# A change to a kernel

A Trainium2 kernel in raw Bass. Each change is traced through the code before it is run; then its result is given, and at the end why.

## The inputs

From the reference program:

~~~python
D_MODEL = 1024
BATCH = 1
SEQ = 256
DEPTH = 2
GRID_W = 64
CTX_LEN = 256
EPS = 1e-6
ROPE_THETA = 10000.0
NEG = -1e30
HEAD_DIM = 64
BLOCK = 128
WINDOW = 128
FOURIER_DIM = D_MODEL // 2
FOURIER_GROUPS = 4
FOURIER_GROUP_DIM = FOURIER_DIM // FOURIER_GROUPS
WIN_HEADS = (D_MODEL // 2) // HEAD_DIM
WIN_KV_HEADS = WIN_HEADS // 4
MIX_IN_DIM = FOURIER_DIM + (WIN_HEADS + 2 * WIN_KV_HEADS) * HEAD_DIM
DIFF_HEADS = D_MODEL // (2 * HEAD_DIM)
FFN_DIM = 2816
N_EXPERTS = 8
TOP_K = 2
EXPERT_DIM = 7 * D_MODEL // 2
kernel_name = "hybrid_fourier_window_diffattn_moe_dit"
_drawn_inputs = setup_inputs
def setup_inputs(seed: int = 0) -> dict:
    key = jax.random.key(seed)
    ks = jax.random.split(key, 20)
    n_even = (DEPTH + 1) // 2
    n_odd = DEPTH // 2
    f32 = jnp.float32
    def w(k, shape, fan_in, gain=1.0):
        return jax.random.normal(k, shape, f32) * (gain * fan_in ** -0.5)
    return {
        "x": jax.random.normal(ks[0], (BATCH, SEQ, D_MODEL), f32),
        "c": jax.random.normal(ks[1], (BATCH, D_MODEL), f32),
        "ctx": jax.random.normal(ks[2], (BATCH, CTX_LEN, D_MODEL), f32),
        "c_ctx": jax.random.normal(ks[3], (D_MODEL,), f32),
        "ada_w": w(ks[4], (DEPTH, D_MODEL, 6 * D_MODEL), D_MODEL, 0.5),
        "ada_b": 0.01 * jax.random.normal(ks[5], (DEPTH, 6 * D_MODEL), f32),
        "norm_g": 1.0 + 0.01 * jax.random.normal(ks[6], (DEPTH, 4, D_MODEL), f32),
        "mix_in_w": w(ks[7], (n_even, D_MODEL, MIX_IN_DIM), D_MODEL),
        "mix_out_w": w(ks[8], (n_even, D_MODEL, D_MODEL), D_MODEL),
        "win_sink": 0.5 * jax.random.normal(ks[9], (n_even, WIN_HEADS), f32),
        "diff_qkv_w": w(ks[10], (n_odd, D_MODEL, 3 * D_MODEL), D_MODEL),
        "diff_out_w": w(ks[11], (n_odd, D_MODEL, D_MODEL), D_MODEL),
        "diff_lambda": 0.1 * jax.random.normal(ks[12], (n_odd, 4, HEAD_DIM), f32),
        "diff_subln_g": 1.0 + 0.01 * jax.random.normal(ks[13], (n_odd, 2 * HEAD_DIM), f32),
        "ffn_in_w": w(ks[14], (n_even, D_MODEL, 2 * FFN_DIM), D_MODEL),
        "ffn_out_w": w(ks[15], (n_even, FFN_DIM, D_MODEL), FFN_DIM),
        "router_w": w(ks[16], (n_odd, D_MODEL, N_EXPERTS), D_MODEL),
        "expert_in_w": w(ks[17], (n_odd, N_EXPERTS, D_MODEL, 2 * EXPERT_DIM), D_MODEL),
        "expert_out_w": w(ks[18], (n_odd, N_EXPERTS, EXPERT_DIM, D_MODEL), EXPERT_DIM),
    }
def setup_inputs(seed=0):
    import zlib
    import numpy as np
    out = dict(_drawn_inputs(seed))
    spreads = {}
    factors = {'norm_g': 3.357, 'win_sink': 64.0, 'diff_subln_g': 26.904}
    for name, (base, spread) in spreads.items():
        noise = np.random.default_rng([zlib.crc32(name.encode()), seed]).standard_normal(out[name].shape)
        drawn = base * np.exp(spread * noise) if base else spread * noise
        out[name] = __import__('jax').numpy.asarray(drawn.astype(out[name].dtype))
    for name, factor in factors.items():
        out[name] = (out[name] * factor).astype(out[name].dtype)
    return out
~~~

## The kernel

This version passes the check below. Parts that the changes do not touch are left out, as marked.

~~~python
from contextlib import ExitStack
import math
import numpy as np
import concourse.bass as bass
from concourse import mybir
F32 = mybir.dt.float32
F32R = mybir.dt.float32r
I32 = mybir.dt.int32
ACT = mybir.ActivationFunctionType
ALU = mybir.AluOpType
AX_X = mybir.AxisListType.X
P = 128
D = 1024
DK = D // P
SEQ = 256
TILES = 4
XT = 2
# ... lines 18 to 22 left out
NE = 8
ED = 3584
CAP = 96
GROUP = 32
SMALL = 64
SMALL_PLACES = (1, 4, 7)
N_SMALL = len(SMALL_PLACES)
STEPS = 4
WIDTH = [1024, 1024, 1024, 512]
ROUNDS = 3
RING0 = 17
RING = 14
SCALE = HD ** -0.5
LAM_INIT = 0.8 - 0.6 * math.exp(-0.3)
RAW = 6
SPL = 3
BLK = 2048
# ... lines 40 to 45 left out
B_MOE = B_DOUT + 4
GROUPS = 6
ADA_BLOCKS = GROUPS * DK
N_RAW = B_MOE + ADA_BLOCKS
def step_blocks(kind, s_, ahead=0):
    return [(kind, s_, b, ahead) for b in range(WIDTH[s_] // (128 if kind == "in" else 256))]
HEAD = step_blocks("in", 0)
LAST = []
for s_ in range(1, STEPS):
    LAST += step_blocks("in", s_) + step_blocks("out", s_ - 1)
CYCLE = LAST + step_blocks("in", 0, 1) + step_blocks("out", STEPS - 1)
LAST = LAST + step_blocks("out", STEPS - 1)
EB = len(CYCLE)
ROUND = HEAD + CYCLE * (NE - 1) + LAST
# ... lines 60 to 77 left out
    at = 2 * (i - 6) + place - 1
    return [PE_ADA + 16 + 2 * at + n for n in range(2)] if 0 <= at < 4 else []
SUM_AT = {(4, 6): 3, (6, 6): 4, (8, 7): 5}
U0 = 16
T0 = 32
C0 = 16
U1 = 16
T_ID, T_TRI, T_ROPE, T_DFT = 0, 128, 384, 576
# ... lines 86 to 116 left out
def backbone(nc, x, c, ctx_in, c_ctx, ada_w, ada_b, norm_g, mix_in_w, mix_out_w, win_sink, diff_qkv_w,
# ... lines 118 to 120 left out
    def sb(name, shape, dt=F32):
        return stack.enter_context(nc.sbuf_tensor(name, shape, dt))
    RES = sb("residual", [P, TILES, D])
    WRAW = sb("w_raw", [P, RAW, BLK])
    ID = sb("ident", [P, P])
    CST = sb("cond_stationary", [P, DK, 32])
    MROW = sb("mod_rows", [40, 2, P])
    COL = sb("mod_cols", [P, 40])
    ACOL = sb("scale_cols", [P, 2, DK])
# ... lines 130 to 135 left out
    RSTD = sb("rstd", [P, 16])
# ... lines 137 to 141 left out
    SUMS = sb("row_sums", [P, 4])
    RL = sb("row_recip", [P, 8])
    NRL = sb("row_recip_lam", [P, 4])
    LAM = sb("lam", [P, 4])
    GSUB = sb("subln_col", [P, 2])
    CNT = sb("overflow", [1, 1], I32)
    RANK = sb("ranks", [P, 4, NE])
    PAIR = sb("rank_pairs", [P, NE, NE])
    ORD = sb("order", [1, NE], I32)
# ... lines 151 to 156 stand in the diff
    CUR = sb("cur_pa", [P, 2, XT])
    def area(*specs):
        with ExitStack() as s:
            return [s.enter_context(nc.sbuf_tensor(n, sh, dt)) for n, sh, dt in specs]
    W0 = 2 * SPL * BLK + 8192
    WHI, WLO, HT, WORK, MODB, T2 = area(("w_hi", [P, SPL, BLK], F32R), ("w_lo", [P, SPL, BLK], F32R),
                                        ("h_t", [P, 2, DK, 512], F32R), ("work", [P, 12288], F32),
                                        ("mod_buf", [P, 1536], F32), ("tables", [P, 512], F32))
    _, ASP = area(("pad_a", [P, W0 + 12288], F32), ("act_split", [P, 2, 2, 512], F32R))
    _, ZT, P1, PT1 = area(("pad_z", [P, W0 - 8192], F32), ("z_t1", [P, 2, DK, 256], F32R), ("p1", [P, 4, 512], F32),
                          ("pt1", [P, 4, 256], F32))
    _, POST2 = area(("pad_p", [P, W0 - 4096], F32), ("post2", [P, 4, D], F32))
    (WMOE, HTE, YS, PTR, YACC, ONEHOT, SIL) = area(
        ("w_moe", [P, 2 * SPL, BLK], F32), ("h_te", [P, DK, CAP], F32), ("y_split", [P, 2, D], F32R),
        ("onehot_t", [P, 2 * P], F32R), ("y_acc", [P, XT, D], F32), ("onehot", [P, XT, CAP], F32),
# ... lines 172 to 178 stand in the diff
        return ASP[:, part, k, :] if k < 2 else HT[:, part, (k - 2) % 8, :]
    def work(off, *dims):
        n = int(np.prod(dims))
        v = WORK[:, off:off + n]
        if len(dims) == 1:
            return v
        names = "abcd"[:len(dims)]
        return v.rearrange(f"p ({' '.join(names)}) -> p {' '.join(names)}",
                           **{k: d for k, d in zip(names[1:], dims[1:])})
# ... lines 188 to 206 left out
    OA = work(10240, XT, D)
    ROT1 = MODB[:, 0:512]
    XN = {0: work(5120, TILES, D), 1: work(0, TILES, D), 2: work(4096, TILES, D)}
    TF = {0: work(0, 2, 512), 1: work(4096, 2, 512), 2: work(8192, 2, 512)}
    JUNK0 = work(1024, D)
    POST = {0: (work(5120, 2, D), work(7168, D), (work(8192, D), work(10240, D)), work(9216, D)),
# ... lines 213 to 219 stand in the diff
    MT = MODB[:, 0:1024].rearrange("p (g n) -> p g n", g=2)
    PT2 = PT1.rearrange("p a b -> p (a b)").rearrange("p (u c q) -> p u c q", u=2, c=4)
# ... lines 222 to 224 left out
    UPPER, ONES, IOTA, IOTA8 = TM[:, 0:P], TM[:, P:2 * P], TM[:, 2 * P:3 * P], TM[:, 3 * P:3 * P + 16]
    mod = nc.dram_tensor("mod_scratch", [2, 2, 6 * D], F32, kind="Internal").ap()
# ... lines 227 to 233 stand in the diff
    w_landed = [sem(f"w_landed{i}") for i in range(RING0)]
    hi_done = sem("hi_done")
# ... lines 236 to 241 left out
    tab_in = sem("tab_in")
    rope_in = sem("rope_in")
# ... lines 244 to 251 stand in the diff
    cond_tr = sem("cond_tr")
    cond_rdy = sem("cond_rdy")
# ... lines 254 to 259 left out
    cols_tr = sem("cols_tr")
# ... lines 261 to 277 left out
    post_done = sem("post_done")
    dve_chain = sem("dve_chain")
# ... lines 280 to 298 left out
    pv_done = sem("pv_done")
# ... lines 300 to 312 left out
    o_norm = sem("o_norm")
    o_tr = sem("o_tr")
# ... lines 315 to 320 stand in the diff
    e_ready = sem("e_ready")
    pos_rdy = sem("pos_rdy")
# ... lines 323 to 328 left out
    hte_ready = sem("hte_ready")
# ... lines 330 to 351 left out
    for n in range(2):
        blocks += cols512(mix_out_w[0], 0, 512 * n),
        src = mix_out_w[0, 512:1024, 512 * n:512 * n + 512].rearrange("(g j d) n -> g d j n", g=2, j=4)
# ... lines 355 to 371 left out
    raw_order = [("ada", a) for a in range(8)] + [("w", r) for r in range(5)]
# ... lines 373 to 378 left out
    for n, (kind, i) in enumerate(raw_order):
        s = n % RAW
        total[s] += 16 * (len(blocks[i]) if kind == "w" else 1)
        if kind == "w":
            slot_w[i], land_w[i] = s, total[s]
        else:
# ... lines 385 to 400 stand in the diff
        def count(top, size):
# ... lines 402 to 408 stand in the diff
        kind, s_ = ROUND[n][:2]
        w = ring(slot_of(rnd, n))
# ... lines 411 to 417 left out
    UNIT_BANK = {0: ((0, 1, 2, 3), (4, 5, 6, 7)), 1: ((0, 1, 2, 3), (4, 5, 6, 7)), 2: ((0, 1, 2, 3), (2, 3, 6, 7))}
    block = stack.enter_context(nc.Block())
    @block.sync
    def _(sp):
        sp.dma_start(MROW[0:8, 0, :], c[0].rearrange("(k p) -> k p", p=P)).then_inc(crow_in, 16)
        sp.dma_start(MROW[8:16, 0, :], c_ctx.rearrange("(k p) -> k p", p=P)).then_inc(crow_in, 16)
        sp.dma_start(ID[:], tables[:, T_ID:T_ID + P]).then_inc(crow_in, 16)
        for t in range(XT):
            sp.dma_start(RES[:, t, :], x[0, t * P:(t + 1) * P, :]).then_inc(x_in, 16)
        for n, (kind, i) in enumerate(raw_order):
            if n >= RAW:
                was, j = raw_order[n - RAW]
# ... lines 430 to 450 left out
        def fetch(rnd, e, n, order=None):
# ... lines 452 to 455 left out
            if kind == "out" and s_ < STEPS - 1:
                rows = expert_out_w[0, e, 1024 * s_ + 256 * b:1024 * s_ + 256 * b + 256, :]
                sp.dma_start(w, rows.rearrange("(p j) n -> p j n", j=2)).then_inc(done, 16)
            elif kind == "out":
                rows = expert_out_w[0, e, 1024 * s_ + 256 * b:1024 * s_ + 256 * b + 256, :]
                sp.dma_start(w, rows.rearrange("(j p) n -> p j n", p=P)).then_inc(done, 16)
            elif s_ < STEPS - 1:
                rows = expert_in_w[0, e, b * P:(b + 1) * P, :].rearrange("p (u n) -> p u n", u=2)
                sp.dma_start(w, rows[:, :, 1024 * s_:1024 * s_ + 1024]).then_inc(done, 16)
            else:
                for u in range(2):
                    rows = expert_in_w[0, e, 2 * b * P:(2 * b + 2) * P, ED * u + 1024 * s_:ED * u + ED]
                    sp.dma_start(w[:, :, u, :], rows.rearrange("(k p) n -> p k n", p=P)).then_inc(done, 16)
        def refill(rnd, e, n, turns=0):
            sp.wait_ge(used, moe_base(rnd) + turns * EB + max(n - RING + 1, 0))
            fetch(rnd, e, n)
        def experts(rnd):
# ... lines 473 to 485 stand in the diff
                for n in range(RING):
                    refill(rnd, 0, n)
            if rnd == 0:
                order = [0]
                for n in range(RING0, len(ROUND)):
                    if len(order) == 1 and ROUND[n][3]:
                        sp.wait_ge(order_rdy, 1)
                        order += [sp.value_load(ORD[0:1, j:j + 1], min_val=0, max_val=NE - 1) for j in RANK_AT[1:]]
                    sp.wait_ge(used, B_MOE + n - RING0 + 1)
# ... lines 495 to 506 left out
        with sp.If(more > 0):
            for rnd in range(1, ROUNDS):
                experts(rnd)
            sp.wait_ge(over_rdy, XT)
        sp.end_ifs()
        for t in range(XT):
            sp.wait_ge(fin_rdy, t + 1)
            sp.dma_start(out[0, t * P:(t + 1) * P, :], POST[3][2][t]).then_inc(out_done, 16)
        sp.wait_ge(out_done, 16 * XT)
    @block.gpsimd
    def _(pool):
        def bias(g):
            for c_ in range(4):
                at = 2048 * (g % 3) + 512 * c_
                src = ada_b[g // 3:g // 3 + 1, at:at + 512].broadcast_to([2, 512])
                pool.dma_start(MT[32 * c_:32 * c_ + 2, g % 2, :], src).then_inc(bias_in[g % 2], 16)
        def store(g):
            pool.wait_ge(ada_out, g + 1)
            for c_ in range(4):
                at = 2048 * (g % 3) + 512 * c_
# ... lines 527 to 549 stand in the diff
        bias(1)
        pool.wait_ge(row_tr, 1)
        bias(2)
        store(1)
        pool.wait_ge(mod_stored[1], 64)
        bias(3)
# ... lines 556 to 558 left out
        pool.wait_ge(pv_done, U0)
# ... lines 560 to 562 left out
        bias(5)
# ... lines 564 to 566 left out
        gate_rows(1)
        pool.wait_ge(used, B_QKV)
# ... lines 569 to 583 stand in the diff
        at = [0]
        def hi_upto(n):
            for b in range(at[0], min(n, B_MOE)):
                act.wait_ge(landed[slot_w[b]], land_w[b])
                if b >= SPL:
                    act.wait_ge(used, b - SPL + 1)
                act.activation(WHI[:, b % SPL, :], WRAW[:, slot_w[b], :], ACT.Copy).then_inc(hi_done, 1)
            at[0] = max(at[0], n)
        squared = [0]
        def sqrt(c0, n, count=D, of=None):
            act.wait_ge(*(of or (sq_done, squared[0])))
            act.activation(STD[:, c0:c0 + n], SS[:, c0:c0 + n], ACT.Sqrt, bias=EPSC[:],
                           scale=1.0 / count).then_inc(std_ready, 1)
        def square(src, junk, col):
            if squared[0]:
                act.wait_ge(sq_done, squared[0])
            squared[0] += 1
            act.activation(junk, src, ACT.Square, accum_out=SS[:, col:col + 1]).then_inc(sq_done, 1)
        def norm_hi(s, st, ahead=None):
# ... lines 603 to 664 left out
        at[0] = 1
# ... lines 666 to 804 left out
        for u in range(U1):
            p = u % 2
            act.wait_ge(p_tr, T0 + u + 1)
            if u >= 2:
                act.wait_ge(pv_done, U0 + u - 1)
            act.activation(PT2[:, p, :, :], ps[:, 4 + p, :].rearrange("p (c q) -> p c q", c=4),
                           ACT.Copy).then_inc(pt_even if p == 0 else pt_odd, 1)
# ... lines 812 to 819 left out
        output1(U1 - 1)
        sqrt(8, 8, 2 * HD, (o_raw, U1))
        act.wait_ge(lam_dve, 2)
        for b in range(4):
            act.wait_ge(o_tr, b + 1)
            act.activation(ZT[:, 0, 2 * b:2 * b + 2, :], ps[:, b, :].rearrange("p (h t) -> p h t", h=2), ACT.Copy,
# ... lines 826 to 856 stand in the diff
                J = STEPS * NE * rnd + e * STEPS
                h, q = WIDTH[s_] // 2, WIDTH[s_] // 4
# ... lines 859 to 868 left out
            def transposed(e, s_):
                J = STEPS * NE * rnd + e * STEPS
                act.wait_ge(tr_ready, J + (s_ + 1))
                if capacity(rnd, e) == SMALL:
                    n = 4 * P if s_ < STEPS - 1 else 2 * P
                    act.activation(ACTT[:, s_ % 2, 0:n], ps[:, 5, 0:n], ACT.Copy).then_inc(actt_ready, 1)
# ... lines 875 to 886 left out
            def cycle(e, last=False):
# ... lines 888 to 891 left out
                cap = capacity(rnd, e)
                act.activation(PTR[0:cap, :], ps[0:cap, 7, 0:2 * P], ACT.Copy).then_inc(pt_done, 1)
# ... lines 894 to 896 left out
                if not last:
                    hte(NE * rnd + e + 2, capacity(rnd, 0 if rnd else e + 1))
                transposed(e, 3)
# ... lines 900 to 906 stand in the diff
                    cycle(e)
            else:
# ... lines 909 to 916 left out
        act.wait_ge(hn_done, XT)
        act.activation(STD[:, 0:1], EPSC[:], ACT.Sqrt, bias=EPSC[:], scale=1.0 / D)
        def finish(rounds, sq, std):
            for t in range(XT):
# ... lines 921 to 923 left out
                act.activation(POST[3][3], YACC[:, t, :], ACT.Square, accum_out=SS[:, 4 + t:5 + t]).then_inc(sq, 1)
# ... lines 925 to 934 left out
    def _(pe):
        def mm(out_, l, r, first, last):
            return pe.matmul(out_, l, r, start=first, stop=last, skip_group_check=True)
# ... lines 938 to 969 left out
        def linear(b, src, streams, banks, before=None, done=None, between=None):
# ... lines 971 to 1166 left out
        for st in range(2):
# ... lines 1168 to 1222 left out
        for u in range(U1):
            p = u % 2
            if u < U1 - 2:
                pe.wait_ge(exps, U0 + u + 1)
                scores1(u + 2)
            pe.wait_ge(prob_scaled, U0 + u + 1)
# ... lines 1229 to 1235 left out
        values1(U1 - 1)
        pe.wait_ge(o_norm, 2)
        for b_ in range(4):
            for hh in range(2):
                for t in range(XT):
                    h = 2 * b_ + hh
# ... lines 1242 to 1270 stand in the diff
        def in_block(kk, w, width):
            h, q_ = width // 2, width // 4
            first, last = kk == 0, kk == DK - 1
# ... lines 1274 to 1282 left out
        def hidden(s_, m, j, tg):
            if s_ < STEPS - 1:
                x = 2 * m + j
                at = 128 * x + 32 * tg if m < 2 else 128 * (x - 4) + 96 if tg == 0 else \
                    128 * (4 + j) + 64 * (tg - 1) + 32 * (m - 2)
            else:
                x = 2 * m + j
                at = 128 * x + 32 * tg if m < 1 else 128 * (x - 2) + 96 if tg == 0 else \
                    256 + 64 * (tg - 1) + 32 * (x - 2)
            return ACTT[:, s_ % 2, at:at + GROUP]
        def out_block(s_, m, w):
            for j in range(2):
                first = s_ == 0 and m == 0 and j == 0
# ... lines 1296 to 1311 left out
        def small_out_block(s_, m, w):
            for j in range(2):
                first = s_ == 0 and m == 0 and j == 0
# ... lines 1315 to 1322 left out
        def experts(rnd):
# ... lines 1324 to 1378 left out
            def cycle(e, last=False):
                J = STEPS * NE * rnd + e * STEPS
                N = 9 * rnd + e
                at = len(ROUND) - len(LAST) if last else 8
                for n in range(at, len(ROUND) if last else 8 + EB):
# ... lines 1384 to 1396 left out
                    if kind == "out" and s_ < STEPS - 1 and b == 1:
                        pe.wait_ge(actt_ready, J + (s_ + 1))
                        if s_ == STEPS - 2 and not last:
                            pe.wait_ge(hte_ready, NE * rnd + e + 2)
                        transposes(e, s_ + 1)
                        if s_ == 0:
                            for t in range(XT):
                                cap = capacity(rnd, e)
                                ins = pe.transpose(ps[0:cap, 7, t * P:(t + 1) * P], ONEHOT[:, t, 0:cap], ID[:])
                            ins.then_inc(ptt_ready, 1)
                    if (kind, s_, b) == ("in", STEPS - 1, 3) and not last:
                        pe.wait_ge(actt_ready, J + STEPS - 1)
                        gather(NE * rnd + e + 2, capacity(rnd, 0 if rnd else e + 1))
# ... lines 1410 to 1417 stand in the diff
                    cycle(e)
            else:
# ... lines 1420 to 1433 left out
    def _(dve):
        at = [0]
        links = [0]
        def link(ins):
            links[0] += 1
            ins.then_inc(dve_chain, 1)
            dve.wait_ge(dve_chain, links[0])
# ... lines 1441 to 1446 left out
        event, squared, rstds = [0], [0], [0]
        def rstd(c0, n, count, lk=link, root=None):
            ms, std, y0, y1 = (v[:, c0:c0 + n] for v in (MS, STD, Y0, Y1))
            lk(dve.tensor_scalar(ms, SS[:, c0:c0 + n], -0.5 / count, -0.5 * EPS, ALU.mult, ALU.add))
            if root is None:
                event[0] += 1
            dve.wait_ge(*(root or (std_ready, event[0])))
            lk(dve.reciprocal(y0, std))
            if n == 1:
                lk(dve.scalar_tensor_tensor(out=y1, in0=y0, scalar=y0, in1=ms, op0=ALU.mult, op1=ALU.mult))
            else:
                lk(dve.tensor_tensor(y1, y0, y0, ALU.mult))
                lk(dve.tensor_tensor(y1, y1, ms, ALU.mult))
            lk(dve.scalar_tensor_tensor(out=RSTD[:, c0:c0 + n], in0=y1, scalar=1.5, in1=y0, op0=ALU.add, op1=ALU.mult))
        def wait_squares(n):
            squared[0] += n
            dve.wait_ge(sq_done, squared[0])
# ... lines 1464 to 1470 left out
        def modulate(s, st, mid=None, ahead=None):
# ... lines 1472 to 1493 left out
            for u in range(4):
# ... lines 1495 to 1509 left out
                elif u:
                    low(u - 1)
            if not mid:
# ... lines 1513 to 1532 stand in the diff
                                          in1=RES[:, t, :], op0=ALU.mult, op1=ALU.add))
            dve.sem_inc(post_done, 1)
        def boundary(p, first, count):
            s = p + 1
            lo_upto(first + 1)
            gates(p, count)
            for st in range(2):
                dve.wait_ge(prod_done, p + 1) if st == 0 else dve.wait_ge(used, first)
# ... lines 1541 to 1549 left out
                dve.sem_inc(rstd_ready, 1)
# ... lines 1551 to 1564 left out
        def rotate(dst, src, tile, heads, rot, end=None):
# ... lines 1566 to 1763 left out
        dve.wait_ge(o_raw, U1)
        sub_norm(1)
        lo_upto(B_DOUT + SPL)
        for b in range(4):
            dve.wait_ge(z_hi, 8 + U0 + b + 1)
            dve.scalar_tensor_tensor(out=ZT[:, 1, 2 * b:2 * b + 2, :],
                                     in0=ps[:, b, :].rearrange("p (h t) -> p h t", h=2), scalar=GSUB[:, 1:2],
                                     in1=ZT[:, 0, 2 * b:2 * b + 2, :].bitcast(F32), op0=ALU.mult,
# ... lines 1772 to 1798 stand in the diff
            link(dve.tensor_tensor(CD, EQ, io8, ALU.mult))
            link(dve.tensor_reduce(i_, CD, AX_X, ALU.min))
            link(dve.tensor_tensor(oh, io8, i_.broadcast_to(wide), ALU.is_equal))
        first_max(L, M1, I1, O1)
        link(dve.scalar_tensor_tensor(out=L2, in0=O1, scalar=NEG, in1=L, op0=ALU.mult, op1=ALU.add))
        first_max(L2, M2, I2, O2)
        link(dve.tensor_tensor(AS, O1, O2, ALU.add))
# ... lines 1806 to 1823 stand in the diff
            link(dve.scalar_tensor_tensor(out=key, in0=ps[:, 7, 16:24], scalar=float(NE), in1=IOTA8[:, 0:NE],
                                          op0=ALU.mult, op1=ALU.subtract))
            link(dve.tensor_scalar(key[:, 0:1], key[:, 0:1], 1e5, None, ALU.add))
            link(dve.tensor_tensor(PAIR[:], key.unsqueeze(1).broadcast_to(square_), key.unsqueeze(2).broadcast_to(square_),
                                   ALU.is_gt))
            link(dve.tensor_reduce(rank, PAIR[:], AX_X, ALU.add))
            link(dve.tensor_scalar(less, rank, NE - N_SMALL - 0.5, float(SMALL - CAP), ALU.is_gt, ALU.mult))
            link(dve.tensor_tensor(PAIR[:], rank.unsqueeze(1).broadcast_to(square_),
                                   IOTA[:, 0:NE].unsqueeze(2).broadcast_to(square_), ALU.is_equal))
            link(dve.tensor_tensor(PAIR[:], PAIR[:], IOTA[:, 0:NE].unsqueeze(1).broadcast_to(square_), ALU.mult))
            link(dve.tensor_reduce(key, PAIR[:], AX_X, ALU.add))
            link(dve.tensor_copy(ORD[:], key[0:1, :]))
            dve.sem_inc(order_rdy, 1)
        def overflow_flag():
            link(dve.tensor_tensor(RANK[:, 3, :], ps[:, 7, 16:24], RANK[:, 2, :], ALU.subtract))
            link(dve.tensor_reduce(GT[:, 0, :], RANK[:, 3, :], AX_X, ALU.max))
            link(dve.tensor_scalar(GT[:, 0, :], GT[:, 0, :], float(CAP), None, ALU.is_gt))
            link(dve.tensor_copy(CNT[0:1, 0:1], GT[0:1, 0, :]))
            dve.sem_inc(flag_rdy, 1)
        def experts(rnd):
            n0 = 9 * rnd
            def onehot(src, n, cap):
                dve.tensor_copy(CUR[:], src).then_inc(cur_done, 1)
# ... lines 1847 to 1858 left out
            def gate(n, e):
                dve.tensor_copy(GCUR[:], G9[:, :, bass.ds(e, 1)]).then_inc(gate_done, 1)
# ... lines 1861 to 1880 left out
            if rnd:
                dve.wait_ge(gather_rdy, NE * rnd)
                if rnd == 1:
                    less = RANK[:, 2, :].unsqueeze(2).broadcast_to([P, NE, XT])
                    dve.tensor_tensor(PA[:, 0:NE, 0, :], PA[:, 0:NE, 0, :], less, ALU.subtract).then_inc(caps_taken, 1)
                    dve.wait_ge(caps_taken, 1)
                dve.tensor_scalar(PA[:, :, 0, :], PA[:, :, 0, :], -float(CAP), None, ALU.add).then_inc(cur_done, 1)
                dve.wait_ge(cur_done, 9 * rnd)
# ... lines 1889 to 1896 stand in the diff
            if not rnd:
                order[1:NE] = [dve.value_load(ORD[0:1, j:j + 1], min_val=0, max_val=NE - 1) for j in RANK_AT[1:]]
            def cycle(e, last=False):
# ... lines 1900 to 1904 left out
                if not last:
                    at = order[e + 1] if rnd == 0 else e + 1
# ... lines 1907 to 1917 left out
            else:
                for e in range(NE - 1):
                    cycle(e)
                    if e == 1:
# ... lines 1922 to 1928 stand in the diff
                accumulate(n0 + NE, i, i)
            dve.wait_ge(acc_done, (n0 + 9) * 4 + 1)
        flag = []
        experts(0)
        def finish(lk, sq, std, rdy):
            gb, _, tmp, _ = POST[3]
# ... lines 1935 to 1938 left out
            for t in range(XT):
                dve.scalar_tensor_tensor(out=tmp[t], in0=tmp[t], scalar=RSTD[:, 4 + t:5 + t], in1=RES[:, t, :],
                                         op0=ALU.mult, op1=ALU.add).then_inc(rdy, 1)
# ... lines 1942 to 1976 left out
~~~

## The check

Each version is built for the chip and then run in the instruction-level simulator with its race detector on. The run must end, and the outputs must be finite and agree with the reference within bounds. A version can fail by a data race, a semaphore race, a deadlock, NaN or inf, wrong values, a read of memory that it has not written, or a refusal by the build. The simulator fills memory that was never written with NaN and refuses most reads of bytes that still belong to an earlier tile. The race detector takes semaphore waits and drains, with what follows from them, as order. Queue order serves between TensorE's matmuls and transposes, except in the row-tile case below; on another engine it does not order a compute instruction's write after an earlier compute instruction's read, whatever the distance. It also counts as data races, when nothing orders them, two engines on one PSUM bank and 32-partition quadrant, reads included; two matmuls from different row tiles of one tiling mode into one bank and quadrant; and two Pool instructions in which different Q7 cores both read or both write the same 16 partitions, the cores being counted from each operand's start partition. A wait on an engine's compute instruction covers its earlier compute instructions. Most reads of SBUF or PSUM bytes last written under another tensor's name are refused, padding included.

## Change 1, to the kernel above

~~~diff
--- before.py
+++ after.py
@@ -151,6 +151,10 @@
     ESUM = sb("sum_cols", [P, 64])
     RW = sb("router", [P, DK, NE])
     LG = sb("logits", [P, 10, XT, NE])
+    RPROD = sb("router_products", [P, DK, NE])
+    RBIAS = sb("router_bias", [P, 2, NE])
+    FOLD = sb("quarter_sum", [P, NE])
+    PART = sb("logit_parts", [P, XT, P])
     G9 = sb("gates", [P, XT, NE + 1])
     GCUR = sb("cur_gate", [P, XT, 1])
     PA = sb("pos_assign", [P, NE + 1, 2, XT])
@@ -172,7 +176,6 @@
         ("silu_g", [P, 768], F32))
     _, XW = area(("pad_x", [P, W0 - BLK], F32), ("w_extra", [P, BLK], F32))
     _, HN = area(("pad_b", [P, W0 + 12288], F32), ("h_nat", [P, XT, D], F32))
-    _, HTF = area(("pad_c", [P, W0 + 4096], F32), ("h_tf", [P, DK, 256], F32))
     TM = RES[:, 2, 0:400]
     ACTN = RES[:, 3, 0:768]
     def act_split(part, k):
@@ -213,7 +216,8 @@
             1: (work(0, 2, D), work(2048, D), (work(11264, D), work(10240, D)), work(3072, D)),
             2: (POST2[:, 0:1, :], POST2[:, 1, :], POST2[:, 2, :], POST2[:, 3, :]),
             3: (work(4096, 1, D), work(5120, D), (work(0, D), work(1024, D)), work(2048, D))}
-    SCB, SHB, NGB = work(0, D), work(1024, D), work(2048, D)
+    HTF = work(10240, DK, 256)
+    ARW = CST[:, :, 0:NE]
     ACTT = work(10240, 2, 768)
     SPARE = work(6144, 2, BLK)
     FREED = work(0, 2, BLK)
@@ -227,7 +231,7 @@
     ps = stack.enter_context(nc.psum_tensor("ps", [P, 8, 512], F32))
     def sem(name):
         return stack.enter_context(nc.semaphore(name))
-    rows_in = [sem(f"rows_in{i}") for i in range(3)]
+    rows_in = [sem(f"rows_in{i}") for i in range(4)]
     mod_stored = [sem(f"mod_stored{i}") for i in range(GROUPS)]
     bias_in = [sem(f"bias_in{i}") for i in range(2)]
     landed = [sem(f"landed{i}") for i in range(RAW)]
@@ -244,8 +248,8 @@
     crow_in = sem("crow_in")
     small_in = sem("small_in")
     gate_in = sem("gate_in")
+    last_gate_in = sem("last_gate_in")
     lam_in = sem("lam_in")
-    moe_in = sem("moe_in")
     tm_in = sem("tm_in")
     out_done = sem("out_done")
     crow_silu = sem("crow_silu")
@@ -315,6 +319,13 @@
     hn_done = sem("hn_done")
     h_tr = sem("h_tr")
     h_evac = sem("h_evac")
+    router_cols = sem("router_cols")
+    bias_rdy = sem("bias_rdy")
+    parts_rdy = sem("parts_rdy")
+    parts_evac = sem("parts_evac")
+    x_scaled = sem("x_scaled")
+    hte_first = sem("hte_first")
+    counts_rdy = sem("counts_rdy")
     logits_rdy = sem("logits_rdy")
     assign_rdy = sem("assign_rdy")
     d_ready = sem("d_ready")
@@ -385,16 +396,16 @@
             slot_a[i], land_a[i] = s, total[s]
     def moe_base(rnd):
         return B_MOE + NE * EB * rnd
+    LATER = [0, 1] + list(range(4, 4 + RAW + 2 * SPL))
+    assert len(LATER) == RING
     def slot_of(rnd, n):
-        return n % (RING if rnd else RING0)
+        return LATER[n % RING] if rnd else n % RING0
     def ring(r):
-        if r < 2:
-            return SPARE[:, r, :]
-        if r < 2 + RAW:
-            return WRAW[:, (N_RAW + r - 2) % RAW, :]
-        if r < RING:
-            return WMOE[:, r - 2 - RAW, :]
-        return XW[:] if r == RING else FREED[:, r - RING - 1, :]
+        if r < 4:
+            return SPARE[:, r, :] if r < 2 else FREED[:, r - 2, :]
+        if r < 4 + RAW:
+            return WRAW[:, (N_RAW + r - 4) % RAW, :]
+        return WMOE[:, r - 4 - RAW, :] if r < RING0 - 1 else XW[:]
     def moe_parts(n):
         return 2 if ROUND[n][:2] == ("in", STEPS - 1) else 1
     def moe_landed(rnd, e, n):
@@ -402,7 +413,7 @@
             return sum(16 * moe_parts(m) for m in range(n % size, top, size))
         if rnd == 0:
             return count(n + 1, RING0)
-        first = sum(16 * moe_parts(m) for m in range(n % RING, len(ROUND), RING0))
+        first = sum(16 * moe_parts(m) for m in range(slot_of(rnd, n), len(ROUND), RING0))
         return first + (rnd - 1) * count(len(ROUND), RING) + \
             e * (count(8 + 2 * EB, RING) - count(8 + EB, RING)) + count(n + 1, RING)
     def moe_view(rnd, n):
@@ -473,13 +484,15 @@
             if rnd == 0:
                 sp.wait_ge(scores, U0 + U1)
                 for n in range(RING0):
-                    if 2 <= n < 2 + RAW:
-                        was, j = raw_order[N_RAW - RAW + n - 2]
+                    if n == 2:
+                        sp.wait_ge(pv_done, U0 + U1)
+                    elif 4 <= n < 4 + RAW:
+                        was, j = raw_order[N_RAW - RAW + n - 4]
                         assert was == "w"
                         sp.wait_ge(lo_done, j + 1)
-                    elif n == 2 + RAW:
+                    elif n == 4 + RAW:
                         sp.wait_ge(used, B_MOE)
-                    elif n == RING:
+                    elif n == RING0 - 1:
                         sp.wait_ge(hn_done, XT)
                     fetch(0, 0, n)
             else:
@@ -527,23 +540,23 @@
                 pool.dma_start(mod[g // 3, :, at:at + 512],
                                MT[32 * c_:32 * c_ + 2, g % 2, :]).then_inc(mod_stored[g], 16)
         def mod_rows(s):
-            layer, piece, gi = [None, (0, 3, 2), (1, 0, 0)][s]
-            if s == 2:
-                pool.wait_ge(cols_tr, 1)
+            layer, piece, gi = [None, (0, 3, 2), (1, 0, 0), (1, 3, 2)][s]
+            if s >= 2:
+                pool.wait_ge(cols_tr, s - 1)
             src = norm_g[layer, gi].rearrange("(k p) -> k p", p=P)
             pool.dma_start(MROW[32:40, s % 2, :], src).then_inc(rows_in[s], 16)
-            for g in ((1, 2) if s == 1 else (3,)):
+            for g in [None, (1, 2), (3,), (4, 5)][s]:
                 pool.wait_ge(mod_stored[g], 64)
-            for st in range(2):
+            for st in range(2 if s < 3 else 1):
                 src = mod[layer, st, piece * D:(piece + 2) * D].rearrange("(k p) -> k p", p=P)
                 pool.dma_start(MROW[16 * st:16 * st + 16, s % 2, :], src).then_inc(rows_in[s], 16)
         def gate_rows(p):
             layer, piece, gi = [(0, 2, 1), (0, 5, 3), (1, 2, 1), (1, 5, 3)][p]
-            gb, ngb = POST[p][0], POST[p][1]
+            gb, ngb, rows = POST[p][0], POST[p][1], gate_in if p < 3 else last_gate_in
             for st in range(gb.shape[1]):
                 src = mod[layer, st:st + 1, piece * D:(piece + 1) * D]
-                pool.dma_start(gb[:, st, :], src.broadcast_to([P, D])).then_inc(gate_in, 16)
-            pool.dma_start(ngb, norm_g[layer, gi:gi + 1, :].broadcast_to([P, D])).then_inc(gate_in, 16)
+                pool.dma_start(gb[:, st, :], src.broadcast_to([P, D])).then_inc(rows, 16)
+            pool.dma_start(ngb, norm_g[layer, gi:gi + 1, :].broadcast_to([P, D])).then_inc(rows, 16)
         pool.dma_start(MROW[32:40, 0, :], norm_g[0, 0].rearrange("(k p) -> k p", p=P)).then_inc(rows_in[0], 16)
         pool.wait_ge(mt_zero, 1)
         bias(0)
@@ -569,15 +582,10 @@
         pool.dma_start(ROPE, tables[:, T_ROPE:T_ROPE + 192]).then_inc(rope_in, 16)
         lam_row = diff_lambda.rearrange("a b d -> a (b d)")
         pool.dma_start(T2[:, 0:256], lam_row.broadcast_to([P, 256])).then_inc(lam_in, 16)
-        for g in (4, 5):
-            pool.wait_ge(mod_stored[g], 64)
+        mod_rows(3)
         pool.wait_ge(pv_done, U0 + U1)
         gate_rows(2)
-        pool.dma_start(SCB, mod[1, 0:1, 4 * D:5 * D].broadcast_to([P, D])).then_inc(moe_in, 16)
-        pool.dma_start(SHB, mod[1, 0:1, 3 * D:4 * D].broadcast_to([P, D])).then_inc(moe_in, 16)
-        pool.dma_start(NGB, norm_g[1, 2:3, :].broadcast_to([P, D])).then_inc(moe_in, 16)
         pool.dma_start(TM, tables[:, T_MOE:T_MOE + 400]).then_inc(tm_in, 16)
-        pool.wait_ge(logits_rdy, 1)
         gate_rows(3)
     @block.scalar
     def _(act):
@@ -826,31 +834,39 @@
                            scale=GSUB[:, 1:2]).then_inc(z_hi, 1)
         hi_upto(B_DOUT + 2 + SPL)
         act.activation(STD[:, 12:13], EPSC[:], ACT.Sqrt)
+        def logit_parts(t):
+            act.wait_ge(parts_rdy, t + 1)
+            act.activation(PART[:, t, :], ps[:, 6, P * t:P * t + P], ACT.Copy).then_inc(parts_evac, 1)
         for t in range(XT):
             act.wait_ge(prod_done, 3) if t == 0 else act.wait_ge(used, B_MOE)
             square_products(2, (t,))
             sqrt(t, 1)
-        for t in range(XT):
+            if t == 1:
+                for b in range(2):
+                    act.wait_ge(h_tr, b + 1)
+                    act.activation(HTF[:, 4 * b:4 * b + 4, 0:P], ps[:, 4 + b, :].rearrange("p (k t) -> p k t", k=4),
+                                   ACT.Copy).then_inc(h_evac, 1)
+                logit_parts(0)
             act.wait_ge(post_done, 9 + t)
             square(RES[:, t, :], POST[2][3], 4 + t)
-        sqrt(4, 2)
-        for b in range(4):
-            act.wait_ge(h_tr, b + 1)
-            act.activation(HTF[:, 4 * (b % 2):4 * (b % 2) + 4, P * (b // 2):P * (b // 2) + P],
-                           ps[:, b, :].rearrange("p (k t) -> p k t", k=4), ACT.Copy).then_inc(h_evac, 1)
+            sqrt(4 + t, 1)
+        logit_parts(1)
+        act.wait_ge(x_scaled, 1)
+        for t in range(XT):
+            act.activation(HN[:, t, :], RES[:, t, :], ACT.Copy, scale=RSTD[:, 4 + t:5 + t]).then_inc(hn_done, 1)
         act.wait_ge(d_ready, 1)
         act.activation(LG[:, 9, :, 0:1], LG[:, 9, :, 1:2], ACT.Exp).then_inc(e_ready, 1)
         def experts(rnd):
             base = moe_base(rnd)
-            def hte(n, cap):
+            def hte(n, cap, first=False):
                 act.wait_ge(gather_rdy, n)
-                if cap == SMALL:
-                    act.activation(HTE[:, :, 0:SMALL], ps[:, 5, :].rearrange("p (k s) -> p k s", k=DK),
-                                   ACT.Copy).then_inc(hte_ready, 1)
-                    return
-                act.activation(HTE[:, 0:5, :], ps[:, 5, 0:5 * CAP].rearrange("p (k s) -> p k s", k=5), ACT.Copy)
-                act.activation(HTE[:, 5:8, :], ps[:, 6, 0:3 * CAP].rearrange("p (k s) -> p k s", k=3),
-                               ACT.Copy).then_inc(hte_ready, 1)
+                for k in range(DK):
+                    bank, at = (5, k) if k < 5 or cap == SMALL else (6, k - 5)
+                    ins = act.activation(HTE[:, k, 0:cap], ps[:, bank, at * cap:(at + 1) * cap], ACT.Identity,
+                                         bias=COL[:, k:k + 1], scale=ACOL[:, 0, k:k + 1])
+                    if first and k < DK - 1:
+                        ins.then_inc(hte_first, 1)
+                ins.then_inc(hte_ready, 1)
             def step_end(s_):
                 return 8 + max(n for n, x in enumerate(LAST) if x[:2] == ("in", s_)) + 1
             def silu(e, s_, ahead=0):
@@ -900,7 +916,7 @@
                 if not last:
                     silu(e + 1, 0, len(step_blocks("out", STEPS - 1)))
                 yhi(e, last)
-            hte(NE * rnd + 1, CAP)
+            hte(NE * rnd + 1, CAP, rnd == 0)
             silu(0, 0)
             if rnd:
                 with act.Fori(0, NE - 1) as e:
@@ -1242,29 +1258,44 @@
                     ins = pe.transpose(ps[:, b_, hh * 256 + t * P:hh * 256 + t * P + P],
                                        OA[:, t, h * P:(h + 1) * P], ID[:])
             ins.then_inc(o_tr, 1)
+        pe.wait_ge(rows_in[3], 32)
+        pe.transpose(ps[:, 7, 0:40], MROW[0:40, 1, :], ID[0:40, 0:40]).then_inc(cols_tr, 1)
         pe.wait_ge(z_lo, 12 + U0)
         linear(B_DOUT, ZT, [range(2)], range(0, 8, 2))
         linear(B_DOUT + 2, ZT, [(0,), (1,)], range(1, 8, 2), done=True)
-        pe.wait_ge(small_in, 32)
-        for t in range(XT):
-            pe.wait_ge(hn_done, t + 1)
+        def x_transposes(t, bank):
+            pe.wait_ge(post_done, 9 + t)
             for k in range(DK):
-                ins = pe.transpose(ps[:, 2 * t + k // 4, (k % 4) * P:(k % 4 + 1) * P],
-                                   HN[:, t, k * P:(k + 1) * P], ID[:])
+                ins = pe.transpose(ps[:, bank + k // 4, (k % 4) * P:(k % 4 + 1) * P], RES[:, t, k * P:(k + 1) * P], ID[:])
                 if k % 4 == 3:
                     ins.then_inc(h_tr, 1)
+        def router_parts(t):
             for k in range(DK):
-                pe.wait_ge(h_evac, 2 * t + k // 4 + 1)
-                ins = mm(ps[:, 4, t * NE:(t + 1) * NE], HTF[:, k, t * P:(t + 1) * P], RW[:, k, :], k == 0, k == DK - 1)
-        ins.then_inc(logits_rdy, 1)
+                if k % 4 == 0:
+                    pe.wait_ge(h_evac, 2 * t + k // 4 + 1)
+                q = GROUP * (k % 4)
+                ins = mm(ps[q:q + GROUP, 6, P * t:P * t + P], CST[:, k, :], HTF[:, k, P * t:P * t + P], k < 4, k >= 4)
+            ins.then_inc(parts_rdy, 1)
+        def fold(t):
+            pe.wait_ge(parts_evac, t + 1)
+            return mm(ps[:, 7, 64 + NE * t:64 + NE * t + NE], PART[:, t, :], FOLD[:], True, True)
+        pe.wait_ge(router_cols, 1)
+        pe.wait_ge(tm_in, 16)
+        mm(ps[:, 7, 96:96 + NE], ONES, RBIAS[:, 0, :], True, True).then_inc(bias_rdy, 1)
+        x_transposes(0, 4)
+        router_parts(0)
+        fold(0)
+        x_transposes(1, 0)
+        router_parts(1)
+        fold(1).then_inc(logits_rdy, 1)
         pe.wait_ge(assign_rdy, 1)
-        pe.wait_ge(tm_in, 16)
         A0, A1 = LG[:, 6, 0, :], LG[:, 6, 1, :]
         mm(ps[:, 7, 0:8], UPPER, A0, True, True)
-        mm(ps[:, 7, 8:16], ONES, A0, True, False)
-        mm(ps[:, 7, 8:16], UPPER, A1, False, True)
+        mm(ps[:, 7, 8:16], UPPER, A1, True, False)
+        mm(ps[:, 7, 8:16], ONES, A0, False, True).then_inc(pos_rdy, 1)
         mm(ps[:, 7, 16:24], ONES, A0, True, False)
-        mm(ps[:, 7, 16:24], ONES, A1, False, True).then_inc(pos_rdy, 1)
+        mm(ps[:, 7, 16:24], ONES, A1, False, True).then_inc(counts_rdy, 1)
+        pe.wait_ge(hn_done, XT)
         QUARTERS = [(1, 0), (1, 1), (2, 0), (2, 1)]
         def group(tg):
             return slice(GROUP * tg, GROUP * tg + GROUP)
@@ -1410,8 +1441,11 @@
             if rnd:
                 pe.wait_ge(acc_done, 36 * rnd + 1)
             gather(NE * rnd + 1, CAP)
-            pe.wait_ge(hte_ready, NE * rnd + 1)
+            if rnd:
+                pe.wait_ge(hte_ready, NE * rnd + 1)
             for n in range(8):
+                if rnd == 0:
+                    pe.wait_ge(*((hte_first, n + 1) if n < DK - 1 else (hte_ready, 1)))
                 product(0, n, STEPS * NE * rnd, CAP)
             if rnd:
                 with pe.Fori(0, NE - 1) as e:
@@ -1513,20 +1547,20 @@
                 low(3)
         def gates(p, count):
             gb, ngb = POST[p][0], POST[p][1]
-            dve.wait_ge(gate_in, count)
+            dve.wait_ge(gate_in if p < 3 else last_gate_in, count)
             for st in range(gb.shape[1]):
                 link(dve.tensor_tensor(gb[:, st, :], gb[:, st, :], ngb, ALU.mult))
         def gated(p, t):
             gb, _, tmp, _ = POST[p]
             return dve.tensor_tensor(tmp[t % 2].rearrange("p (a b) -> p a b", a=2), ps[:, 2 * t:2 * t + 2, :],
                                      gb[:, t // 2, :].rearrange("p (a b) -> p a b", a=2), ALU.mult)
-        def scaled_update(t):
+        def gated_product(t):
             gb, _, tmp, _ = POST[2]
-            link(dve.scalar_tensor_tensor(out=tmp.rearrange("p (a b) -> p a b", a=2), in0=ps[:, 2 * t:2 * t + 2, :],
-                                          scalar=RSTD[:, t:t + 1],
-                                          in1=gb[:, t // 2, :].rearrange("p (a b) -> p a b", a=2),
-                                          op0=ALU.mult, op1=ALU.mult))
-            link(dve.tensor_tensor(RES[:, t, :], RES[:, t, :], tmp, ALU.add))
+            link(dve.tensor_tensor(tmp.rearrange("p (a b) -> p a b", a=2), ps[:, 2 * t:2 * t + 2, :],
+                                   gb[:, 0, :].rearrange("p (a b) -> p a b", a=2), ALU.mult))
+        def last_update(t):
+            link(dve.scalar_tensor_tensor(out=RES[:, t, :], in0=POST[2][2], scalar=RSTD[:, t:t + 1],
+                                          in1=RES[:, t, :], op0=ALU.mult, op1=ALU.add))
             dve.sem_inc(post_done, 1)
         def update(p, t):
             link(dve.scalar_tensor_tensor(out=RES[:, t, :], in0=POST[p][2][t % 2], scalar=RSTD[:, t:t + 1],
@@ -1772,27 +1806,47 @@
                                      op1=ALU.subtract).then_inc(z_lo, 1)
         lo_upto(B_DOUT + 2 + SPL)
         gates(2, 128)
-        dve.wait_ge(moe_in, 48)
-        link(dve.scalar_tensor_tensor(out=SCB, in0=SCB, scalar=1.0, in1=NGB, op0=ALU.add, op1=ALU.mult))
-        for t in range(XT):
+        dve.wait_ge(cols_tr, 4)
+        link(dve.tensor_copy(COL[:], ps[:, 7, 0:40]))
+        link(dve.scalar_tensor_tensor(out=ACOL[:, 0, :], in0=COL[:, DK:2 * DK], scalar=1.0, in1=COL[:, 32:40],
+                                      op0=ALU.add, op1=ALU.mult))
+        dve.wait_ge(small_in, 32)
+        link(dve.tensor_tensor(ARW, RW[:], ACOL[:, 0, :].unsqueeze(2).broadcast_to([P, DK, NE]), ALU.mult))
+        link(dve.tensor_tensor(RPROD[:], RW[:], COL[:, 0:DK].unsqueeze(2).broadcast_to([P, DK, NE]), ALU.mult))
+        link(dve.tensor_reduce(RBIAS[:, 0, :], RPROD.rearrange("p k e -> p e k"), AX_X, ALU.add))
+        link(dve.tensor_reduce(FOLD[:], ID.rearrange("p (q e) -> p e q", q=4)[:, 0:NE, :], AX_X, ALU.add))
+        dve.sem_inc(router_cols, 1)
+        link(dve.memset(G9[:], 0.0))
+        link(dve.memset(PA[:], 0.0))
+        def rows_in_turn(t):
             wait_squares(1)
+            gated_product(t)
             rstd(t, 1, D)
-            scaled_update(t)
-        wait_squares(2)
-        rstd(4, 2, D)
-        for t in range(XT):
-            link(dve.scalar_tensor_tensor(out=HN[:, t, :], in0=RES[:, t, :], scalar=RSTD[:, 4 + t:5 + t], in1=SCB,
-                                          op0=ALU.mult, op1=ALU.mult))
-            dve.tensor_tensor(HN[:, t, :], HN[:, t, :], SHB, ALU.add).then_inc(hn_done, 1)
-        dve.wait_ge(logits_rdy, 1)
-        dve.wait_ge(tm_in, 16)
+            last_update(t)
+        rows_in_turn(0)
+        dve.wait_ge(bias_rdy, 1)
+        link(dve.tensor_copy(RBIAS[:, 1, :], ps[:, 7, 96:96 + NE]))
+        event[0] += 1
+        squared[0] += 1
+        rows_in_turn(1)
+        for b in range(2):
+            if b:
+                wait_squares(1)
+                rstd(4, 2, D)
+                dve.sem_inc(x_scaled, 1)
+            dve.wait_ge(h_tr, XT + b + 1)
+            dve.tensor_copy(HTF[:, 4 * b:4 * b + 4, P:2 * P], ps[:, b, :].rearrange("p (k t) -> p k t", k=4)
+                            ).then_inc(h_evac, 1)
         L, EQ, CD, O1, L2, O2, AS = (LG[:, n, :, :] for n in range(7))
         M1, M2, I1, I2 = (LG[:, 7, :, 2 * n:2 * n + 1] for n in range(4))
         GT, GA, GB = LG[:, 8, :, 0:1], LG[:, 8, :, 1:2], LG[:, 8, :, 2:3]
         EX, DF = LG[:, 9, :, 0:1], LG[:, 9, :, 1:2]
         io8 = IOTA8.rearrange("p (t e) -> p t e", t=2)
         wide = [P, XT, NE]
-        link(dve.tensor_copy(L, ps[:, 4, 0:16].rearrange("p (t e) -> p t e", t=2)))
+        dve.wait_ge(logits_rdy, 1)
+        for t in range(XT):
+            link(dve.scalar_tensor_tensor(out=L[:, t, :], in0=ps[:, 7, 64 + NE * t:64 + NE * t + NE],
+                                          scalar=RSTD[:, 4 + t:5 + t], in1=RBIAS[:, 1, :], op0=ALU.mult, op1=ALU.add))
         def first_max(lg, m, i_, oh):
             link(dve.tensor_reduce(m, lg, AX_X, ALU.max))
             link(dve.tensor_tensor(EQ, lg, m.broadcast_to(wide), ALU.is_equal))
@@ -1806,18 +1860,17 @@
         dve.sem_inc(assign_rdy, 1)
         link(dve.tensor_tensor(DF, M2, M1, ALU.subtract))
         dve.sem_inc(d_ready, 1)
-        dve.wait_ge(e_ready, 1)
-        link(dve.tensor_scalar(GT, EX, 1.0, None, ALU.add))
-        link(dve.reciprocal(GA, GT))
-        link(dve.tensor_tensor(GB, GA, EX, ALU.mult))
-        link(dve.tensor_tensor(EQ, O1, GA.broadcast_to(wide), ALU.mult))
-        link(dve.tensor_tensor(CD, O2, GB.broadcast_to(wide), ALU.mult))
-        link(dve.memset(G9[:], 0.0))
-        link(dve.tensor_tensor(G9[:, :, 1:], EQ, CD, ALU.add))
-        link(dve.memset(PA[:], 0.0))
+        link(dve.tensor_copy(PA[:, 0:NE, 1, :], AS.rearrange("p t e -> p e t")))
         dve.wait_ge(pos_rdy, 1)
         link(dve.tensor_copy(PA[:, 0:NE, 0, :], ps[:, 7, 0:16].rearrange("p (t e) -> p e t", t=2)))
-        link(dve.tensor_copy(PA[:, 0:NE, 1, :], AS.rearrange("p t e -> p e t")))
+        def expert_gates():
+            dve.wait_ge(e_ready, 1)
+            link(dve.tensor_scalar(GT, EX, 1.0, None, ALU.add))
+            link(dve.reciprocal(GA, GT))
+            link(dve.tensor_tensor(GB, GA, EX, ALU.mult))
+            link(dve.tensor_tensor(EQ, O1, GA.broadcast_to(wide), ALU.mult))
+            link(dve.tensor_tensor(CD, O2, GB.broadcast_to(wide), ALU.mult))
+            link(dve.tensor_tensor(G9[:, :, 1:], EQ, CD, ALU.add))
         def expert_order():
             square_ = [P, NE, NE]
             key, rank, less = (RANK[:, n, :] for n in range(3))
@@ -1889,8 +1942,10 @@
             onehot(PA[:, 0, :, :], 9 * rnd + 1, CAP)
             order = list(range(NE + 1))
             if not rnd:
+                dve.wait_ge(counts_rdy, 1)
                 expert_order()
                 overflow_flag()
+                expert_gates()
                 dve.memset(YACC[:], 0.0).then_inc(acc_done, 1)
             dve.memset(PTR[:].bitcast(F32), 0.0)
             dve.memset(YS[:].bitcast(F32), 0.0).then_inc(y_lo, 1)
@@ -1922,7 +1977,7 @@
                         flag.append(dve.value_load(CNT[0:1, 0:1], min_val=0, max_val=1))
             cycle(NE - 1, True)
             if not rnd:
-                gates(3, 160)
+                gates(3, 32)
             gate(n0 + NE, order[NE - 1] + 1 if rnd == 0 else NE)
             ylo(NE - 1)
             for i in range(4):
~~~

### Trace

**1. The diff, hunk by hunk.**
- Allocations: adds `RPROD`, `RBIAS`, `FOLD`, `PART`. `HTF` moves to `work(10240, DK, 256)` and `ARW` becomes `CST[:, :, 0:NE]`.
- Semaphores: `rows_in` grows to 4. `last_gate_in`, `router_cols`, `bias_rdy`, `parts_rdy`, `parts_evac`, `x_scaled`, `hte_first` and `counts_rdy` are new. `moe_in` goes.
- Ring: `LATER`, `slot_of`, `ring`, `moe_landed` and the SP prefetch waits.
- Pool: `mod_rows(3)`; `gate_rows(3)` loses its `logits_rdy` wait.
- ACT: evacuates the t=0 transposes, copies `PART`, writes `HN`, and applies scale and bias in `hte`.
- PE: column transpose to bank 7, bias matmul to bank 7, transposes to banks 4,5 and 0,1, router parts to bank 6, fold to bank 7, and positions and counts in bank 7 under two semaphores.
- DVE: column math, `rows_in_turn`, t=1 evacuation, logits, positions, and gates moved later.

**2. Ring.** Do the later rounds keep consistent slots? `LATER` = 0,1,4..15 has 14 entries. EB = 28 + 14 = 42 = 3·14, so the looped slots repeat. `first` counts round-0 landings of `slot_of(rnd, n)` with stride 17, which is the semaphore of that physical slot. The lines indexing `w_landed` in `fetch` are left out. Slots 2 and 3 (`FREED`, work 0..4095) wait `pv_done` U0+U1. Slot 4 waits `lo_done` of `raw_order[N_RAW-6]`, whose raw slot it takes. Slot 10 waits `used` B_MOE. Slot 16 (`XW`, offset 18432) overlies `POST2[:, 2:4]` and waits `hn_done` 2. That follows `x_scaled`, which follows both `last_update`s and all squares.

**3. `mod_rows(3)`.** It writes `MROW[:, 1]` after `cols_tr` 2, so the s=1 rows have been read. `rows_in[3]` gets 16 + 16 = 32, as PE waits. Rows 0..7 are shift (piece 3), 8..15 scale, 32..39 gain. `ACOL[:, 0]` = (scale+1)·gain uses COL 8..15 and 32..39. These indices match the removed `SCB`/`SHB`/`NGB`. Pool's waits up to here (`used` B_QKV, `cols_tr` 2, `mod_stored` 4 and 5 among them) need nothing behind PE's wait, so PE's wait closes no cycle.

**4. Gate counts.** `gates(2, 128)`: 48 + 48 + 32 = 128. `last_gate_in`: 2·16 = 32. One user of work 4096..6143 after `pv_done`, the read in `finish`, is in lines left out.

**5. Router arithmetic.** `CST[:, k, :]` is 32 columns wide; the first 8 are router weights times `ACOL`. PE writes quadrant q = 32·(k%4) of bank 6, k<4 starting and k≥4 adding, so each quadrant has exactly two matmuls. `FOLD[p, e]` is 1 where p%32 = e, so the other rows multiply by 0. The bias is summed over partitions by `ONES`. Scaling by RSTD and then adding the bias gives the same logits. Overwriting `CST` is after all ada matmuls: `cols_tr` 4 follows `rows_in[3]`, hence `mod_stored[5]`.

**6. Counters.** ACT's order is sq/std for columns 0, 4, 1, 5. DVE takes event 1, skips 2, takes 3, then 4; squares likewise. `h_tr` reaches 1,2 for t=0 (ACT) and 3,4 for t=1 (DVE). `h_evac` 3 needs `h_tr` 3, which PE gives only after having waited `h_evac` 2, so the increments from two engines are ordered.

**7. Bank 6.** PE's t=1 parts write bank 6 after ACT read t=0? `fold(0)` waits `parts_evac` 1 first, which closes it.

**8. Bank 7, columns.** PE's transpose goes to `ps[:, 7, 0:40]`; DVE reads it after `cols_tr` 4. PE's next bank-7 write, the bias matmul, comes after `pe.wait_ge(router_cols, 1)`, and DVE raises that after the COL copy. The output linear uses banks below 4 for the two tiles read, as `gated_product` shows.

**9. Bank 7, bias.** DVE runs `rows_in_turn(0)` (post_done 9), waits `bias_rdy`, then reads `ps[:, 7, 96:104]`. Can PE write bank 7 meanwhile? PE passes `post_done` 9, transposes t=0 into 4,5, waits `h_evac` 1,2 from ACT, does the parts, waits `parts_evac` 1 from ACT, and `fold(0)` writes `ps[:, 7, 64:72]`. In the printed lines ACT reaches that point through `prod_done` 3, `post_done` 9, `used`, its own `sq_done`, `h_tr` and `parts_rdy`; none reports DVE's copy. The first printed report of the copy to PE is `post_done` 10, waited in `x_transposes(1)`, after `fold(0)`. `square_products`' body is left out, so a wait there cannot be excluded. On the printed lines the two are unordered, in the same bank and all four quadrants.

**10. Bank 7, positions.** PE issues `mm(ps[:, 7, 8:16], ONES, A0, False, True).then_inc(pos_rdy, 1)` and then, with nothing between, `mm(ps[:, 7, 16:24], ONES, A0, True, False)` and the `A1` matmul carrying `counts_rdy`. DVE does `dve.wait_ge(pos_rdy, 1)` and immediately copies `ps[:, 7, 0:16]`. `counts_rdy` is waited only inside `experts(0)`, after that copy. So TensorE writes and VectorE reads bank 7 on partitions 0..127 with no order between them. Before the change `pos_rdy` sat on the last of the five matmuls, which covered this.

Do disjoint columns excuse it? The Trainium skill's PSUM page says a collision goes by bank and 32-partition quadrant, not by address, and that a matmul write beside a VectorE read of other columns still collides. All lines are printed here, so no hidden wait can close it.

**11. Remaining places.** `hte` reads banks 5 and 6 after `gather_rdy`, and the gather follows `hn_done` 2. `hte_first` reaches 7, and n = 0..6 wait 1..7, then `hte_ready` 1. `HTF` over `OA` is written after `h_tr`, later in PE order than the `OA` transposes. `PART` is written in full before each fold. No cycle appears: PE waits `h_evac` 3 from DVE, which past `post_done` 10, waited for by PE already, waits only for `h_tr` 3.

**12. Weighing.** Arithmetic, counts and ring hold in the printed lines. Two bank-7 pairs lack order. The bias copy against `fold(0)` comes first in program order. The position copy against the count matmuls rests on printed lines alone. The race detector is expected to report a PSUM bank conflict between TensorE and VectorE.

Verdict before the run: it fails with a data race (chance of passing: 4 in 100).

### Result

The version failed with a data race.

~~~text
PsumBankConflict: PSUM bank conflict (core 0): PE WRITE(ps) and the earlier DVE READ(ps) both use PSUM bank 7, partitions 0-31, and nothing orders them: the earlier instruction is DVE instruction #612 and engine PE is only synchronized with DVE instructions through #611.
Prior Instruction I-19603 : DVE TensorCopy wait:S[bias_rdy]>=1 out=[dt.float32@router_bias_set+8:[[16, 128], [1, 8]]] in=[dt.float32@ps_set+3680:[[4096, 128], [1, 8]]]  update:S[dve_chain]++1
Current Instruction I-9040 :  PE Matmult wait:S[parts_evac]>=1 out=[dt.float32@ps_set+3648:[[4096, 128], [1, 8]]] in=[dt.float32@quarter_sum_set:[[8, 128], [1, 8]], dt.float32@logit_parts_set:[[256, 128], [1, 128]]] start_tensor_calc=True stop_tensor_calc=True tile_size=(128, 128) tile_position=(0, 0) 
~~~

## Trying a fix

Step 9 found this fault: DVE #612 copies `ps[:, 7, 96:104]`, while I-9040 is `fold(0)`. PE needs a report of the copy before that fold, without delaying row 0. Step 10's position copy is the same slip and must follow the count matmuls.

~~~diff
--- before.py
+++ after.py
@@ -1285,4 +1285,5 @@
         x_transposes(0, 4)
         router_parts(0)
+        pe.wait_ge(router_cols, 2)
         fold(0)
         x_transposes(1, 0)
@@ -1827,4 +1828,5 @@
         dve.wait_ge(bias_rdy, 1)
         link(dve.tensor_copy(RBIAS[:, 1, :], ps[:, 7, 96:96 + NE]))
+        dve.sem_inc(router_cols, 1)
         event[0] += 1
         squared[0] += 1
@@ -1862,5 +1864,5 @@
         dve.sem_inc(d_ready, 1)
         link(dve.tensor_copy(PA[:, 0:NE, 1, :], AS.rearrange("p t e -> p e t")))
-        dve.wait_ge(pos_rdy, 1)
+        dve.wait_ge(counts_rdy, 1)
         link(dve.tensor_copy(PA[:, 0:NE, 0, :], ps[:, 7, 0:16].rearrange("p (t e) -> p e t", t=2)))
         def expert_gates():
~~~

The second `router_cols` increment follows the linked bias copy, so `fold(0)` can no longer overlap it. The copy needs only `bias_rdy`, which PE raised before, so no cycle forms, and count 2 cannot arrive before PE passed count 1. Waiting `counts_rdy` covers all five position and count matmuls, which need nothing from the copy. The main risk is a second fault in parts left out, such as the banks written by `product` while `hte` still reads banks 5 and 6. Chance of passing: 83 in 100.

The patched version passed the check.

The run confirms that both bank 7 pairs are now ordered, though not on a chip. The fixes of the two pairs were not tested apart. The patch cures the fault. It gives up the early start of the position copy that the change's `pos_rdy` split allowed, and no printed line waits for `pos_rdy` now. "must follow the count matmuls" says too much: count matmuls made to wait for the copy would also have been ordered. "The copy needs only `bias_rdy`" leaves out `rows_in_turn(0)`, which stands before the copy on DVE. PE has already waited for its end as `post_done` 9 in `x_transposes(0, 4)`, so there is still no cycle.

## Why change 1 failed

The deciding rule is in the message and in the Trainium skill's PSUM page: two engines on one bank and 32-partition quadrant must be ordered, whatever the columns.

Before the change there was no bias copy. The logits were built in bank 4, and DVE read them only after `logits_rdy`, raised by their last matmul. Bank 7 was read after `pos_rdy`, raised by the last of its five matmuls.

On a chip an overlap would raise `PSUM_COLLISION` and could spoil the read. PE's transposes and ACT's evacuations come between, so an overlap of this pair is possible, not certain (not run).

The trace in hindsight. The forecast was right. Step 9 decided it: it named the bias copy and `fold(0)` and traced the missing order.

Recounted, its columns, `post_done` 9 and 10, and `parts_evac` 1 hold. It rested partly on the left-out body of `square_products`; the message settles that no wait there orders the pair. Step 8's remark on the banks of `linear` also rests on a left-out body.

Step 10's second pair, the position copy of `ps[:, 7, 0:16]` against the count matmuls, was not reported, because the run stopped earlier. It follows from printed lines. The patched version does not have it, since the copy now waits for `counts_rdy`, which the last count matmul raises.

To carry over. When a change adds small results to a PSUM bank that already holds others, check every pair of accesses that two engines make to that bank and quadrant, reads and disjoint columns included. When a completion semaphore moves to an earlier matmul, check the matmuls issued after it in the same way.
